# A change to a kernel

A Trainium2 kernel in Tile for eight cores. Each change is traced through the code before it is run; then its result is given, and at the end why.

## The inputs

From the reference program:

~~~python
D_MODEL = 1024
BATCH = 1
SEQ = 1024
DEPTH = 2
CTX_LEN = 256
GRID_W = 64
N_MIXERS = 3
MIXER_POOL = 0
MIXER_ATTN = 1
MIXER_RET = 2
POOL_WINDOWS = (2, 4, 8, 16)
POOL_GROUP = D_MODEL // 4
ATTN_HEADS = 8
ATTN_KV_HEADS = 2
ATTN_HEAD_DIM = D_MODEL // ATTN_HEADS
ATTN_GROUP = ATTN_HEADS // ATTN_KV_HEADS
Q_BLOCK = 128
ROPE_THETA = 10000.0
RET_HEADS = 4
RET_DK = D_MODEL // RET_HEADS
RET_DV = 2 * D_MODEL // RET_HEADS
RET_CHUNK = 128
D_FF = 2816
CONV_WIDTH = 3
EPS = 1e-6
kernel_name = 'hybrid_pool_gqa_retention_convffn_dit'
_drawn_inputs = setup_float32
def setup_float32(seed: int = 0) -> dict:
    key = jax.random.key(0)
    ks = jax.random.split(key, 22)
    n_pool, n_attn, n_ret = _layer_counts()
    d = D_MODEL
    def nrm(k, shape):
        return jax.random.normal(k, shape, jnp.float32)
    def w(k, shape, fan_in, gain=1.0):
        return nrm(k, shape) * (gain * fan_in ** -0.5)
    def ones_noise(k, shape):
        return 1.0 + 0.05 * nrm(k, shape)
    decay_base = jnp.asarray(np.log(2.0 ** (5 + np.arange(RET_HEADS)) - 1.0).astype(np.float32))
    return {
        'x': nrm(ks[0], (BATCH, SEQ, d)),
        'c': nrm(ks[1], (BATCH, d)),
        'ctx': nrm(ks[2], (BATCH, CTX_LEN, d)),
        'c_ctx': nrm(ks[3], (d,)),
        'ada_w': w(ks[4], (DEPTH, d, 6 * d), d, 0.5),
        'ada_b': 0.01 * nrm(ks[5], (DEPTH, 6 * d)),
        'norm_w': ones_noise(ks[6], (DEPTH, 2, d)),
        'pool_w': w(ks[7], (n_pool, 4, POOL_GROUP, POOL_GROUP), POOL_GROUP),
        'pool_b': 0.01 * nrm(ks[8], (n_pool, d)),
        'pool_scale': ones_noise(ks[9], (n_pool, d)),
        'attn_w_qkv': w(ks[10], (n_attn, d, (ATTN_HEADS + 2 * ATTN_KV_HEADS) * ATTN_HEAD_DIM), d),
        'attn_q_gain': ones_noise(ks[11], (n_attn, ATTN_HEAD_DIM)),
        'attn_k_gain': ones_noise(ks[12], (n_attn, ATTN_HEAD_DIM)),
        'attn_w_o': w(ks[13], (n_attn, ATTN_HEADS * ATTN_HEAD_DIM, d), ATTN_HEADS * ATTN_HEAD_DIM),
        'ret_w_in': w(ks[14], (n_ret, d, 2 * RET_HEADS * RET_DK + 2 * RET_HEADS * RET_DV), d),
        'ret_decay_logit': decay_base[None, None, :] + 0.1 * nrm(ks[15], (n_ret, 2, RET_HEADS)),
        'ret_gn_w': ones_noise(ks[16], (n_ret, RET_HEADS * RET_DV)),
        'ret_w_out': w(ks[17], (n_ret, RET_HEADS * RET_DV, d), RET_HEADS * RET_DV),
        'ffn_w_up': w(ks[18], (DEPTH, d, 2 * D_FF), d),
        'ffn_conv_w': w(ks[19], (DEPTH, CONV_WIDTH, 2 * D_FF), CONV_WIDTH),
        'ffn_conv_b': 0.01 * nrm(ks[20], (DEPTH, 2 * D_FF)),
        'ffn_w_down': w(ks[21], (DEPTH, D_FF, d), D_FF),
    }
def setup_float32(seed=0):
    import zlib
    import numpy as np
    out = dict(_drawn_inputs(seed))
    spreads = {}
    factors = {'ctx': 8.0,
     'c_ctx': 3.441,
     'ada_b': 3.839,
     'pool_b': 8.0,
     'pool_scale': 3.914,
     'attn_q_gain': 8.0,
     'attn_k_gain': 8.0,
     'ffn_conv_b': 8.0}
    for name, (base, spread) in spreads.items():
        noise = np.random.default_rng([zlib.crc32(name.encode()), seed]).standard_normal(out[name].shape)
        drawn = base * np.exp(spread * noise) if base else spread * noise
        out[name] = __import__('jax').numpy.asarray(drawn.astype(out[name].dtype))
    for name, factor in factors.items():
        out[name] = (out[name] * factor).astype(out[name].dtype)
    return out
def setup_inputs():
    return {k: jnp.asarray(v).astype(jnp.bfloat16) for k, v in setup_float32(0).items()}
~~~

## The kernel

This version passes the check below. Parts that the changes do not touch are left out, as marked.

~~~python
import numpy as np
import ml_dtypes
import concourse.bass as bass
from concourse import mybir
P = 128
D = 1024
KT = 8
R = 8
G8 = [list(range(8))]
FF = 2816
FS = FF // 8
MT = [(0, 128), (128, 128), (256, 96)]
EPS = 1e-6
# ... lines 14 to 16 left out
AX = mybir.AxisListType
BF = mybir.dt.bfloat16
# ... lines 19 to 40 left out
def _rope_tables():
# ... lines 42 to 49 left out
                out[r, p, 1, axis, 0, :] = -np.sin(ang)
                out[r, p, 1, axis, 1, :] = np.sin(ang)
    return out.reshape(R * P, 256)
def kernel(tc, ins, outs):
    nc = tc.nc
    x, ctx, out = ins["x"], ins["ctx"], outs[0]
    pt_d = nc.inline_tensor(_pool_tables(), name="pooltab")
    rp_d = nc.inline_tensor(_rope_tables(), name="ropetab")
# ... lines 58 to 64 stand in the diff
        wp = es.enter_context(tc.sbuf_pool(name="wp", bufs=1))
        wk = es.enter_context(tc.sbuf_pool(name="wk", bufs=1))
        ps = es.enter_context(tc.psum_pool(name="ps", bufs=1))
# ... lines 68 to 73 stand in the diff
        def bank(shape, dt=F32, at=None):
            if at is None:
                at = ring["banks"][ring["i"] % len(ring["banks"])]
                ring["i"] += 1
            nb[0] += 1
            return ps.tile(shape, dt, name=f"bk{nb[0]}", offset=2048 * at)
        sp, ac = nc.sync, nc.scalar
        def after(later, earlier):
            tc.add_manual_dep(later.ins, earlier.ins.name, mybir.DependencyInfo(mybir.DependencyClass.Sync, mybir.DependencyReason.DATA), reason="load order")
        rows_c = pre.tile([16, P], BF, name="rows_c")
        sp.dma_start(out=rows_c[0:8, :], in_=ins["c"][0].rearrange("(k p) -> k p", p=P))
        ac.dma_start(out=rows_c[8:16, :], in_=ins["c_ctx"].rearrange("(k p) -> k p", p=P))
        ident = cst.tile([P, P], BF, name="ident")
        ac.dma_start(out=ident[:], in_=id_d[:, :])
        wa0 = pre.tile([P, KT, 640], BF, name="wa0")
        for c0, cn in ((0, 384), (384, 256)):
# ... lines 90 to 100 left out
        sp.dma_start(out=rows1[0:96, :], in_=ins["ada_b"].rearrange("l (t p) -> (l t) p", p=P))
        sp.dma_start(out=rows1[96:128, :], in_=ins["norm_w"].rearrange("l j (t p) -> (l j t) p", p=P))
        rows2 = pre.tile([16, P], BF, name="rows2")
        sp.dma_start(out=rows2[0:8, :], in_=ins["pool_b"].rearrange("l (t p) -> (l t) p", p=P))
        sp.dma_start(out=rows2[8:16, :], in_=ins["pool_scale"].rearrange("l (t p) -> (l t) p", p=P))
# ... lines 106 to 108 left out
        sp.dma_start(out=pw[:], in_=ins["pool_w"][0].rearrange("g (k p) n -> p g k n", p=P))
        rowsv = pre.tile([16, FS], BF, name="rowsv")
        for av in range(2):
# ... lines 112 to 114 left out
        wdn = [wp.tile([P, 3, D], BF, name=f"wdn{l}") for l in range(2)]
        wqkv = wp.tile([P, KT, 1536], BF, tag="wq", name="wqkv")
        wo = wp.tile([P, KT, D], BF, tag="wo", name="wo")
        wa1 = wp.tile([P, KT, 768], BF, tag="wx", name="wa1")
        def load_up(l):
            r = []
            for av in range(2):
                r.append(sp.dma_start(
                    out=wup[l][:, :, av, :],
                    in_=ins["ffn_w_up"][l][:, bass.ds(pid_sp * FS + av * FF, FS)].rearrange("(k p) n -> p k n", p=P),
                ))
            return r
        def load_dn(l):
            return [
                sp.dma_start(
                    out=wdn[l][:, 0:2, :],
                    in_=ins["ffn_w_down"][l][bass.ds(pid_sp * FS, 256), :].rearrange("(i p) n -> p i n", p=P),
                ),
                sp.dma_start(out=wdn[l][0:96, 2, :], in_=ins["ffn_w_down"][l][bass.ds(pid_sp * FS + 256, 96), :]),
            ]
        ones = cst.tile([P, P], BF, name="ones")
# ... lines 136 to 147 left out
        def rsqrt(y, src, c1, c0, np_, n, tag):
            hv = wk.tile([P, 64], F32, tag="nr_h" + tag, bufs=2, name="hv")
            t = wk.tile([P, 64], F32, tag="nr_t" + tag, bufs=2, name="nt")
            w = wk.tile([P, 64], F32, tag="nr_w" + tag, bufs=2, name="nw")
            h_, t_, w_ = hv[0:np_, 0:n], t[0:np_, 0:n], w[0:np_, 0:n]
            nc.vector.tensor_scalar(h_, src, 0.5 * c1, 0.5 * c0, ALU.mult, ALU.add)
            nc.vector.tensor_scalar(y.bitcast(I32), h_.bitcast(I32), -0.5, float(0x5F3759DF - (1 << 22)), ALU.mult, ALU.add)
            nc.vector.tensor_tensor(t_, y, y, ALU.mult)
            nc.vector.tensor_tensor(t_, t_, h_, ALU.mult)
            nc.vector.scalar_tensor_tensor(w_, t_, 5.0 / 3.0, t_, ALU.subtract, ALU.mult)
            nc.vector.scalar_tensor_tensor(y, w_, 1.25, y, ALU.add, ALU.mult)
# ... lines 159 to 161 left out
        def gather(dst, src, pat, stream, sizes=None):
            with tc.collective(replica_groups=G8, shared_outs=[dst], sems=1, stream=stream) as cc:
                inc = cc.remote_dma_broadcast_einops(dst, src, remote_sem=cc.sems[0], repeat=pat, sizes=sizes)
                cc.wait_inc(cc.sems[0], inc, acquire=[dst])
        def alltoall(dst, src, pat, stream):
            with tc.collective(replica_groups=G8, shared_outs=[dst], sems=1, stream=stream) as cc:
                inc = cc.remote_dma_broadcast_einops(dst, src, remote_sem=cc.sems[0], rearrange=pat)
                cc.wait_inc(cc.sems[0], inc, acquire=[dst])
        def bc(ap2, n):
            return ap2.unsqueeze(2).to_broadcast([P, 8, n])
        def col(ap, b):
            return ap[:, :, 1 if b == 2 else 0]
# ... lines 174 to 182 left out
        def ada_mm(wa, nt, nm):
            pa = bank([P, nt, 2])
            for t in range(nt):
                for k in range(KT):
                    nc.tensor.matmul(pa[:, t, :], wa[:, k, t * P : (t + 1) * P], cT[:, :, k], start=(k == 0), stop=(k == KT - 1))
            mine = cst.tile([P, nt, 2], F32, name=nm + "m")
            return mine, nc.vector.tensor_copy(mine[:], pa[:])
# ... lines 190 to 196 left out
        BN = [64, 64, 32]
        hA = [pre.tile([P, 8, n], BF, name=f"hA{b}") for b, n in enumerate(BN)]
        xT = [cst.tile([P, 8, n], F32, name=f"xT{b}") for b, n in enumerate(BN)]
        pps = {}
# ... lines 201 to 218 left out
        ORDER = (2, 0, 1)
# ... lines 220 to 232 left out
        t2 = bank([P, 16], BF)
        nc.tensor.transpose(t2[:], rows2[:], ident[0:16, 0:16])
        nc.vector.tensor_copy(v2[:], t2[:])
        tv = bank([P, 3, 16], BF)
        for i, (f0, mp) in enumerate(MT):
# ... lines 238 to 243 left out
        def modA(eng, dst, scv, l, j):
            eng.scalar_tensor_tensor(dst, scv, 1.0, bc(nw15[:, 2 * l + j, :], 2), ALU.add, ALU.mult)
        m0 = cst.tile([P, 40, 2], F32, name="m0")
        A01 = cst.tile([P, 8, 2], F32, name="A01")
        nc.vector.tensor_tensor(m0[:], e0, v1[:, 8:48].unsqueeze(2).to_broadcast([P, 40, 2]), ALU.add)
        modA(nc.vector, A01[:], m0[:, 0:8, :], 0, 0)
        Gs = cst.tile([P, 8, 2], F32, name="Gs")
        Gb = cst.tile([P, 8, 2], F32, name="Gb")
        A02 = cst.tile([P, 8, 2], F32, name="A02")
        B02b = cst.tile([P, 8, 2], BF, name="B02b")
        g02 = cst.tile([P, 8, 2], F32, name="g02")
        nc.gpsimd.tensor_tensor(Gs[:], m0[:, 8:16, :], bc(v2[:, 8:16], 2), ALU.mult)
        nc.gpsimd.tensor_tensor(Gb[:], Gs[:], bc(v2[:, 0:8], 2), ALU.mult)
        def norm_sums(b, sq=None, dts=(0, 8)):
            n = BN[b]
            if sq is None:
# ... lines 260 to 315 stand in the diff
        def taps(l, q0, q1):
            return cvw[:].rearrange("p i (a e) -> p i a e", a=2)[:, :, :, q0:q1]
        def up_bias(l, Bb):
            pb = bank([P, 3, 2, 2])
            for i, (f0, mp) in enumerate(MT):
                for av in range(2):
                    for k in range(KT):
                        nc.tensor.matmul(pb[0:mp, i, av, :], wup[l][:, k, av, f0 : f0 + mp], Bb[:, k, :], start=(k == 0), stop=(k == KT - 1))
            bu = cst.tile([P, 3, 2, 2], F32, name=f"bu{l}")
            nc.vector.memset(bu[:, 2, :, :], 0.0)
            nc.vector.tensor_copy(bu[:, 0:2, :, :], pb[:, 0:2, :, :])
            nc.vector.tensor_copy(bu[0:96, 2, :, :], pb[0:96, 2, :, :])
            bc_ = cst.tile([P, 3, 2, 2], F32, name=f"bc{l}")
            nc.vector.tensor_tensor(bc_[:], bu[:], taps(l, 3 * l + 1, 3 * l + 2).to_broadcast([P, 3, 2, 2]), ALU.mult)
            nc.vector.tensor_tensor(bc_[:], bc_[:], taps(l, 6 + l, 7 + l).to_broadcast([P, 3, 2, 2]), ALU.add)
            return bu, bc_
# ... lines 332 to 347 stand in the diff
            ci = 1 if b == 2 else 0
            u, t0 = (uctx, 0) if b == 2 else (ulat, 512 * b)
            act = wk.tile([P, 3, nt], BF, tag=f"act{nt}", bufs=(2 if nt == 512 else 1), name="act")
            nc_ = [None]
            evs = []
            def finish_pair(i, mp, cv):
                tt = wk.tile([P, 512], BF, tag="tt", bufs=2, name="tt")
                nc.scalar.activation(tt[0:mp, 0:nv], cv[0], ACT.Tanh, scale=0.5)
                nc.gpsimd.tensor_tensor(cv[1], cv[0], cv[1], ALU.mult)
                nc.vector.scalar_tensor_tensor(act[0:mp, i, 0:nv], tt[0:mp, 0:nv], 1.0, cv[1], ALU.add, ALU.mult)
            pend = None
            for i, (f0, mp) in enumerate(MT):
                cv = []
                for av in range(2):
# ... lines 362 to 380 stand in the diff
            finish_pair(*pend)
            return act, evs
        def down(l, b, act, g, stream, dve=(3, 7), hooks={}, halves=False, late=0):
            n = BN[b]
            ci = 1 if b == 2 else 0
            rec = wk.tile([P, R, 8, n], BF, tag="ex", bufs=5, name="rec")
            part = wk.tile([P, R, 8, n], BF, tag="ex", bufs=5, name="part")
            pys = {}
# ... lines 389 to 397 stand in the diff
                    nc.vector.tensor_scalar(part[:, :, dt, :], py[:], g[:, dt, ci : ci + 1], None, ALU.mult)
                else:
                    nc.scalar.activation(part[:, :, dt, :], py[:], ACT.Copy, scale=g[:, dt, ci : ci + 1])
            pieces = ((0, 4), (4, 8)) if halves else ((0, 8),)
            with tc.collective(replica_groups=G8, shared_outs=[rec[:]], sems=len(pieces), stream=stream) as cc:
                waits = []
                for dt in range(8):
                    pys[dt] = bank([P, R, n])
# ... lines 406 to 416 left out
                    if dt + 1 == pieces[len(waits)][1]:
                        d0, d1 = pieces[len(waits)]
                        sem = cc.sems[len(waits)]
                        waits.append((sem, cc.remote_dma_broadcast_einops(rec[:, :, d0:d1, :], part[:, :, d0:d1, :], remote_sem=sem, rearrange="R p S d f -> S p R d f"), d0, d1))
                for sem, inc, d0, d1 in waits:
                    cc.wait_inc(sem, inc, acquire=[rec[:, :, d0:d1, :]])
            return rec
        def fold(b, rec, dts=(0, 8)):
# ... lines 425 to 472 stand in the diff
        A12 = cst.tile([P, 8, 2], F32, name="A12")
        for A_, c0, j in ((A11, 8, 0), (A12, 32, 1)):
            nc.gpsimd.tensor_scalar(A_[:], m1[:, c0 : c0 + 8, :], 1.0, None, ALU.add)
            nc.gpsimd.tensor_tensor(A_[:], A_[:], bc(nw15[:, 2 + j, :], 2), ALU.mult)
        g11 = m1[:, 16:24, :]
        B11 = m1[:, 0:8, :]
        B12b = cst.tile([P, 8, 2], BF, name="B12b")
        nc.gpsimd.tensor_copy(B12b[:], m1[:, 24:32, :])
        g12 = cst.tile([P, 8, 2], F32, name="g12")
        nc.gpsimd.tensor_scalar(g12[:], m1[:, 40:48, :], 0.5, None, ALU.mult)
        wup[1] = wp.tile([P, KT, 2, FS], BF, tag="wx", name="wup1")
        cosq = att.tile([P, 2, P], F32, name="cosq")
        sinq = att.tile([P, 2, P], F32, name="sinq")
        for w in range(2):
            nc.gpsimd.tensor_tensor(cosq[:, w, :], rope[:, 0, :], gains[:, w, :], ALU.mult)
            gs = gains[:, w, :].rearrange("p (a h f) -> p a h f", a=2, h=2)
            rsn = rope[:, 1, :].rearrange("p (a h f) -> p a h f", a=2, h=2)
# ... lines 490 to 495 stand in the diff
        kc = att.tile([P, 64], BF, name="kc")
        kcA = att.tile([P, R, 64], BF, name="kcA")
# ... lines 498 to 689 stand in the diff
            dn = 8 // nh
            d0 = h * dn
            c0, c1 = d0 * P, (d0 + dn) * P
            xb = wk.tile([P, 8, 64], BF, tag="xb", bufs=2, name="xb")
            nc.vector.tensor_tensor(xb[:, 0:dn, :], xT[b][:, d0 : d0 + dn, :], fold(b, rec, (d0, d0 + dn))[:], ALU.add)
            tf = bank([64, dn, P], BF)
            for dt in range(dn):
                nc.tensor.transpose(tf[:, dt, :], xb[:, dt, :], ident[:])
            nc.scalar.copy(fos[b][:, c0:c1], tf[:].rearrange("p a b -> p (a b)"))
        def final_out(b, h, nh, stream):
            dn = 8 // nh
# ... lines 701 to 708 stand in the diff
~~~

## The check

Each version is built for the chip and then run in the instruction-level simulator with its race detector on. The run must end, and the outputs must be finite and agree with the reference within bounds. A version can fail by a data race, a semaphore race, a deadlock, NaN or inf, wrong values, a read of memory that it has not written, or a refusal by the build. The simulator fills memory that was never written with NaN and refuses most reads of bytes that still belong to an earlier tile. Tile gives a tile its slot at its first write; tiles of one tag take their slots in the order in which the code first writes them, while other ready work may be reordered; a deadlock over slots is found when the kernel is built.

## Change 1, to the kernel above

~~~diff
--- before.py
+++ after.py
@@ -58,7 +58,7 @@
     id_d = nc.inline_tensor(np.eye(P, dtype=np.float32).astype(ml_dtypes.bfloat16), name="identtab")
     pid_sp = nc.sync.partition_id()
     pid_act = nc.scalar.partition_id()
-    from contextlib import ExitStack
+    from contextlib import ExitStack, contextmanager
     nb = [0]
     with ExitStack() as es:
         cst = es.enter_context(tc.sbuf_pool(name="cst", bufs=1))
@@ -68,6 +68,19 @@
         pre_es = es.enter_context(ExitStack())
         pre = pre_es.enter_context(tc.sbuf_pool(name="pre", bufs=1))
         pin = tc.keep_in_program_order
+        @contextmanager
+        def strict(*engines):
+            traced = nc.cur_bb.bb.instructions
+            start = len(traced)
+            yield
+            traced = nc.cur_bb.bb.instructions
+            prev = {}
+            for k, i in enumerate(traced):
+                if i.engine in engines:
+                    if k >= start and i.engine in prev:
+                        tc.add_manual_dep(i, prev[i.engine].name, mybir.DependencyInfo(mybir.DependencyClass.NoSync, mybir.DependencyReason.DATA), reason="program order")
+                    prev[i.engine] = i
+        PE_, DV_, AC_ = mybir.EngineType.PE, mybir.EngineType.DVE, mybir.EngineType.Activation
         ring = {"banks": list(range(8)), "i": 0}
         def set_ring(banks):
             ring["banks"], ring["i"] = banks, 0
@@ -260,56 +273,80 @@
                 sq = wk.tile([P, 8, 64], BF, tag="sq", bufs=2, name="sq")
             nc.scalar.activation(sq[:, dts[0] : dts[1], 0:n], xT[b][:, dts[0] : dts[1], :], ACT.Square)
             return sq
-        def norm_scale(b, A, sq, h, B=None, eng=None):
-            n = BN[b]
-            pss = bank([P, n])
+        def n_sums(b, A, sq, at=None):
+            n = BN[b]
+            pss = bank([P, n], at=at)
             for dt in range(8):
-                m_ = nc.tensor.matmul(pss[:], ones[:], sq[:, dt, 0:n], start=(dt == 0), stop=(dt == 7))
-                if dt == 0:
-                    pin(m_)
+                nc.tensor.matmul(pss[:], ones[:], sq[:, dt, 0:n], start=(dt == 0), stop=(dt == 7))
             xa = wk.tile([P, 8, 64], F32, tag="xa", bufs=2, name="xa")
             nc.gpsimd.tensor_tensor(xa[:, :, 0:n], xT[b][:], bc(col(A, b), n), ALU.mult)
+            return pss, xa
+        def n_chain(b, s_):
+            n = BN[b]
             rr = wk.tile([P, 64], F32, tag="rr", bufs=2, name="rr")
-            rsqrt(rr[:, 0:n], pss[:], 1.0 / D, EPS, P, n, "")
-            rb = rr[:, 0:n].unsqueeze(1).to_broadcast([P, 8, n])
+            rsqrt(rr[:, 0:n], s_[0][:], 1.0 / D, EPS, P, n, "")
+            return rr[:, 0:n].unsqueeze(1).to_broadcast([P, 8, n])
+        def n_fin(b, s_, rb, h, B=None, eng=None):
+            n = BN[b]
+            xa = s_[1]
             if B is None:
                 return nc.vector.tensor_tensor(h, xa[:, :, 0:n], rb, ALU.mult)
             nc.vector.tensor_tensor(xa[:, :, 0:n], xa[:, :, 0:n], rb, ALU.mult)
             return eng.tensor_tensor(h, xa[:, :, 0:n], bc(col(B, b), n), ALU.add)
-        def ag_block(b, A, stream):
-            n = BN[b]
-            ha = wk.tile([P, R, 8, n], BF, tag="ex", bufs=5, name="ha")
-            h = wk.tile([P, 8, n], BF, tag=f"h{n}", bufs=2, name="h")
-            ins_ = norm_scale(b, A, norm_sums(b), h[:])
-            gather(ha[:], h[:], "R p k f -> S p R k f", stream)
-            return ha, ins_
-        def pool2(b):
-            n = BN[b]
-            z = bank([P, 8, n])
+        def hbuf(b):
+            n = BN[b]
+            return wk.tile([P, 8, n], BF, tag=f"h{n}", bufs=2, name="h")
+        def exbuf(shape, name):
+            return wk.tile(shape, BF, tag="ex", bufs=5, name=name)
+        def pool_z(b, at):
+            n = BN[b]
+            z = bank([P, 8, n], at=at)
             for g in range(4):
                 for m in range(2):
                     for k in range(2):
                         nc.tensor.matmul(z[:, 2 * g + m, :], pw[:, g, k, m * P : (m + 1) * P], hA[b][:, 2 * g + k, :], start=(k == 0), stop=(k == 1))
+            return z
+        def pool_h(b):
+            nc.vector.tensor_tensor(hA[b][:], pps[b][:], bc(col(A01, b), BN[b]), ALU.mult)
+        def pool_b(b):
+            nc.gpsimd.tensor_tensor(xT[b][:], xT[b][:], bc(col(Gb, b), BN[b]), ALU.add)
+        def pool_s(b, z):
+            n = BN[b]
             tmp = wk.tile([P, 8, 64], F32, tag="tmp", bufs=2, name="tmp")
-            pin(nc.vector.tensor_tensor(tmp[:, :, 0:n], z[:], bc(col(Gs, b), n), ALU.mult))
-            nc.vector.tensor_tensor(xT[b][:], xT[b][:], tmp[:, :, 0:n], ALU.add)
-        has = {}
-        def poolA(b):
-            nc.vector.tensor_tensor(hA[b][:], pps[b][:], bc(col(A01, b), BN[b]), ALU.mult)
-        poolA(2)
-        for b in ORDER:
-            nc.gpsimd.tensor_tensor(xT[b][:], xT[b][:], bc(col(Gb, b), BN[b]), ALU.add)
-            if b == 2:
-                modA(nc.vector, A02[:], m0[:, 24:32, :], 0, 1)
-                poolA(0)
-        nc.gpsimd.tensor_copy(B02b[:], m0[:, 16:24, :])
-        nc.gpsimd.tensor_scalar(g02[:], m0[:, 32:40, :], 0.5, None, ALU.mult)
-        for j, b in enumerate(ORDER):
-            set_ring([0, 1])
-            pool2(b)
-            has[b], ev_h = ag_block(b, A02, f"h{b}")
-            if b == 0:
-                pin(nc.vector.tensor_tensor(hA[1][:], pps[1][:], bc(col(A01, 1), BN[1]), ALU.mult))
+            nc.vector.tensor_tensor(tmp[:, :, 0:n], z[:], bc(col(Gs, b), n), ALU.mult)
+            return tmp
+        def pool_x(b, tmp):
+            nc.vector.tensor_tensor(xT[b][:], xT[b][:], tmp[:, :, 0 : BN[b]], ALU.add)
+        has = {b: exbuf([P, R, 8, BN[b]], "ha") for b in ORDER}
+        h2, h0, h1_ = hbuf(2), hbuf(0), hbuf(1)
+        def ag(b, h):
+            gather(has[b][:], h[:], "R p k f -> S p R k f", f"h{b}")
+        with strict(PE_, DV_, AC_):
+            pool_h(2)
+            z2 = pool_z(2, 0)
+            pool_h(0)
+            z0 = pool_z(0, 1)
+            pool_b(2)
+            pool_b(0)
+            t2 = pool_s(2, z2)
+            pool_x(2, t2)
+            modA(nc.vector, A02[:], m0[:, 24:32, :], 0, 1)
+            sq2 = norm_sums(2)
+            tmp0 = pool_s(0, z0)
+            s2 = n_sums(2, A02, sq2, 2)
+            nc.gpsimd.tensor_copy(B02b[:], m0[:, 16:24, :])
+            rb = n_chain(2, s2)
+            n_fin(2, s2, rb, h2[:])
+            ag(2, h2)
+            pool_x(0, tmp0)
+            sq0 = norm_sums(0)
+            pool_h(1)
+            s0 = n_sums(0, A02, sq0, 3)
+            rb = n_chain(0, s0)
+            n_fin(0, s0, rb, h0[:])
+            ag(0, h0)
+            pool_b(1)
+            nc.gpsimd.tensor_scalar(g02[:], m0[:, 32:40, :], 0.5, None, ALU.mult)
         def convcol(l, q, av, i, mp):
             c0 = 8 * av + (3 * l + q if q < 3 else 6 + l)
             return cvw[0:mp, i, c0 : c0 + 1]
@@ -332,16 +369,18 @@
         def patch(l, act):
             pr = wk.tile([P, 3, 2, 3], F32, tag="pt_p", bufs=1, name="pt_p")
             uv = ulat[:].rearrange("p (i a) t -> p i a t", a=2)[:, :, :, 511:514]
-            nc.vector.tensor_tensor(pr[:], uv, taps(l, 3 * l, 3 * l + 3), ALU.mult)
+            pin(nc.vector.tensor_tensor(pr[:], uv, taps(l, 3 * l, 3 * l + 3), ALU.mult))
             r = wk.tile([P, 3, 2], F32, tag="pt_r", bufs=1, name="pt_r")
-            nc.vector.tensor_reduce(r[:], pr[:], AX.X, ALU.add)
-            nc.vector.tensor_tensor(r[:], r[:], taps(l, 6 + l, 7 + l).squeeze(3), ALU.add)
+            pin(nc.vector.tensor_reduce(r[:], pr[:], AX.X, ALU.add))
+            pin(nc.vector.tensor_tensor(r[:], r[:], taps(l, 6 + l, 7 + l).squeeze(3), ALU.add))
+            yield
             t = wk.tile([P, 3], F32, tag="pt_t", bufs=1, name="pt_t")
-            nc.scalar.activation(t[:], r[:, :, 0], ACT.Tanh, scale=0.5)
-            nc.gpsimd.tensor_tensor(r[:, :, 1], r[:, :, 0], r[:, :, 1], ALU.mult)
-            nc.gpsimd.tensor_scalar(t[:], t[:], 1.0, None, ALU.add)
-            nc.gpsimd.tensor_tensor(act[:, :, 511], t[:], r[:, :, 1], ALU.mult)
-        def up(l, b, ha, bu, hook=None):
+            pin(nc.scalar.activation(t[:], r[:, :, 0], ACT.Tanh, scale=0.5))
+            yield
+            pin(nc.vector.tensor_tensor(r[:, :, 1], r[:, :, 0], r[:, :, 1], ALU.mult))
+            pin(nc.vector.scalar_tensor_tensor(act[:, :, 511], t[:], 1.0, r[:, :, 1], ALU.add, ALU.mult))
+            yield
+        def up(l, b, ha, bu, hook=None, mid={}):
             n = BN[b]
             nt = n * R
             nv = 511 if b == 0 else nt
@@ -362,19 +401,24 @@
                     pu = bank([P, R, n])
                     for k in range(KT):
                         nc.tensor.matmul(pu[0:mp], wup[l][:, k, av, f0 : f0 + mp], ha[:, :, k, :], start=(k == 0), stop=(k == KT - 1))
-                    if callable(bu):
-                        bu = bu()
+                    if (i, av) in mid:
+                        mid[(i, av)]()
                     pf = pu[0:mp].rearrange("p r f -> p (r f)")
                     uu = u[0:mp, 2 * i + av, :]
                     evs.append(nc.scalar.activation(uu[:, 1 + t0 : 1 + t0 + nt], pf, ACT.Identity, bias=bu[0][0:mp, i, av, ci : ci + 1]))
+                    last = hook if i == 2 and av == 1 else None
+                    if last:
+                        next(last)
                     c = wk.tile([P, 512], BF, tag=f"cv{av}", bufs=2, name="cv")
                     o = c[0:mp, 0:nv]
                     nc.scalar.activation(o, pf[:, 0:nv], ACT.Identity, bias=bu[1][0:mp, i, av, ci : ci + 1], scale=convcol(l, 1, av, i, mp))
                     if pend is not None and av == 0:
                         finish_pair(*pend)
-                    if i == 2 and av == 1 and hook:
-                        hook()
+                    if last:
+                        next(last)
                     nc.vector.scalar_tensor_tensor(o, uu[:, t0 : t0 + nv], convcol(l, 0, av, i, mp), o, ALU.mult, ALU.add)
+                    if last:
+                        next(last)
                     nc.vector.scalar_tensor_tensor(o, uu[:, t0 + 2 : t0 + 2 + nv], convcol(l, 2, av, i, mp), o, ALU.mult, ALU.add)
                     cv.append(o)
                 pend = (i, mp, cv)
@@ -389,9 +433,7 @@
             def mm(dt, c0, c1):
                 py = pys[dt][:].rearrange("p r f -> p (r f)")
                 for i, (f0, mp) in enumerate(MT):
-                    m_ = nc.tensor.matmul(py[:, c0:c1], wdn[l][0:mp, i, dt * P : (dt + 1) * P], act[0:mp, i, c0:c1], start=(i == 0), stop=(i == 2), skip_group_check=bool(late))
-                    if i == 0:
-                        pin(m_)
+                    nc.tensor.matmul(py[:, c0:c1], wdn[l][0:mp, i, dt * P : (dt + 1) * P], act[0:mp, i, c0:c1], start=(i == 0), stop=(i == 2), skip_group_check=bool(late))
             def evac(dt):
                 py = pys[dt]
                 if dt in dve:
@@ -425,48 +467,56 @@
             d0, d1 = dts
             psum = bank([P, d1 - d0, BN[b]])
             for r in range(R):
-                m_ = nc.tensor.matmul(psum[:], ident[:], rec[:, r, d0:d1, :], start=(r == 0), stop=(r == R - 1))
-                if r == 0:
-                    pin(m_)
+                nc.tensor.matmul(psum[:], ident[:], rec[:, r, d0:d1, :], start=(r == 0), stop=(r == R - 1))
             return psum
         def fold_add(b, rec, dts=(0, 8)):
             x_ = xT[b][:, dts[0] : dts[1], :]
             nc.vector.tensor_tensor(x_, x_, fold(b, rec, dts)[:], ALU.add)
-        set_ring(list(range(8)))
-        keep = {}
-        def bias0():
-            keep["bu0"] = up_bias(0, B02b)
-            return keep["bu0"]
+        set_ring([0, 1, 2, 3, 4, 5])
+        st = {}
+        def b1_sums():
+            st["s1"] = n_sums(1, A02, st["sq1"], 6)
+            rb = n_chain(1, st["s1"])
+            n_fin(1, st["s1"], rb, h1_[:])
+            ag(1, h1_)
+        with strict(PE_, DV_, AC_):
+            bu0 = up_bias(0, B02b)
+            z1 = pool_z(1, 6)
+            tmp1 = pool_s(1, z1)
+            pool_x(1, tmp1)
+            st["sq1"] = norm_sums(1)
+        with strict(PE_):
+            act2, ev2 = up(0, 2, has[2], bu0, mid={(0, 1): b1_sums})
         pre_es.close()
         att = es.enter_context(tc.sbuf_pool(name="att", bufs=1, reuse_waits="tile"))
-        act2, ev2 = up(0, 2, has[2], bias0)
+        set_ring(list(range(8)))
         for d in load_dn(0):
-            after(d, ev2[2])
-        l1 = sp.dma_start(out=wa1[:], in_=ins["ada_w"][1][:, bass.ds(pid_sp * 768, 768)].rearrange("(k p) n -> p k n", p=P))
-        after(l1, ev2[4])
+            after(d, ev2[4])
         rope = att.tile([P, 2, P], F32, name="rope")
         gains = att.tile([P, 2, P], BF, name="gains")
-        bu0 = keep["bu0"]
-        act0, ev0 = up(0, 0, has[0], bu0)
+        with strict(PE_):
+            act0, ev0 = up(0, 0, has[0], bu0)
+        l1 = sp.dma_start(out=wa1[:], in_=ins["ada_w"][1][:, bass.ds(pid_sp * 768, 768)].rearrange("(k p) n -> p k n", p=P))
+        after(l1, ev0[0])
         for d in (
             sp.dma_start(out=rope[:], in_=rp_d[bass.ds(pid_sp * P, P), :].rearrange("p (a b) -> p a b", a=2)),
             sp.dma_start(out=gains[:, 0, :], in_=ins["attn_q_gain"][:, :].to_broadcast([P, P])),
             sp.dma_start(out=gains[:, 1, :], in_=ins["attn_k_gain"][:, :].to_broadcast([P, P])),
         ):
-            after(d, ev0[0])
+            after(d, ev0[1])
         for j in (2, 0, 1):
             d = sp.dma_start(out=wqkv[:, :, 512 * j : 512 * j + 512], in_=ins["attn_w_qkv"][0][:, 512 * j : 512 * j + 512].rearrange("(k p) n -> p k n", p=P))
             after(d, ev0[{2: 1, 0: 3, 1: 5}[j]])
-        m_1, _ = ada_mm(wa1, 6, "a1")
         e1t = cst.tile([P, R, 6, 2], F32, name="a1e")
-        gather(e1t[:], m_1[:], "R p t c -> S p R t c", "g0")
+        def ada1():
+            m_1, _ = ada_mm(wa1, 6, "a1")
+            gather(e1t[:], m_1[:], "R p t c -> S p R t c", "g0")
+        with strict(PE_):
+            act1, ev1 = up(0, 1, has[1], bu0, hook=patch(0, act0), mid={(0, 0): ada1})
         e1 = e1t[:].rearrange("p r t c -> p (r t) c")
-        act1, ev1 = up(0, 1, has[1], bu0, hook=lambda: patch(0, act0))
         for j in range(2):
             l2 = sp.dma_start(out=wo[:, :, 512 * j : 512 * j + 512], in_=ins["attn_w_o"][0][:, 512 * j : 512 * j + 512].rearrange("(k p) n -> p k n", p=P))
             after(l2, ev1[2 * j])
-        rec2 = down(0, 2, act2, g02, "r2", dve=())
-        rec0 = down(0, 0, act0, g02, "r0", dve=())
         m1 = cst.tile([P, 48, 2], F32, name="m1")
         nc.gpsimd.tensor_tensor(m1[:], e1, v1[:, 48:96].unsqueeze(2).to_broadcast([P, 48, 2]), ALU.add)
         A11 = cst.tile([P, 8, 2], F32, name="A11")
@@ -490,6 +540,10 @@
             so = sinq[:, w, :].rearrange("p (a h f) -> p a h f", a=2, h=2)
             for hf in range(2):
                 nc.gpsimd.tensor_tensor(so[:, :, hf, :], rsn[:, :, hf, :], gs[:, :, 1 - hf, :], ALU.mult)
+        identf = att.tile([P, P], F32, name="identf")
+        nc.gpsimd.tensor_copy(identf[:], ident[:])
+        onesf = att.tile([P, P], F32, name="onesf")
+        nc.gpsimd.memset(onesf[:], 1.0)
         h1 = att.tile([P, 8, 128], BF, name="h1")
         h1c = att.tile([P, 8, 32], BF, name="h1c")
         kvl = att.tile([P, 512], BF, name="kvl")
@@ -498,192 +552,212 @@
         vc = att.tile([32, 256], BF, name="vc")
         vcA = att.tile([P, 2, 256], BF, name="vcA")
         qT = att.tile([P, 2, 8, 64], BF, name="qT")
-        st = {}
-        def ctx_fold():
-            fold_add(2, rec2)
-            st["sqc"] = norm_sums(2)
-        def ctx_norm():
-            norm_scale(2, A11, st["sqc"], h1c[:], B11, nc.gpsimd)
-        def lat_fold():
-            fold_add(0, rec0)
-            st["sq0"] = norm_sums(0)
-        rec1 = down(0, 1, act1, g02, "r1", dve=(2, 6), hooks={0: ctx_fold, 3: ctx_norm, 6: lat_fold}, halves=True)
-        def qknorm(pq, np_, nh, w, roped, scale):
+        def q_sums(pq, np_, nh):
             sq = att.tile([P, P], F32, tag="qsq", bufs=1, name="qsq")
             s = att.tile([P, 8], F32, tag="qs", bufs=2, name="qs")
             for h in range(nh):
                 nc.scalar.activation(sq[0:np_, :], pq[:, h * P : (h + 1) * P], ACT.Square, accum_out=s[0:np_, h : h + 1])
             pw_rsqrt(s[0:np_, 4 : 4 + nh], s[0:np_, 0:nh], P * EPS, np_, nh)
+            return s
+        def q_rope(pq, np_, nh, w, roped):
             t = att.tile([P, 512], F32, tag="qt", bufs=2, name="qt")
-            o = att.tile([P, 512], BF, tag="qo", bufs=2, name="qo")
             tv = t[0:np_, 0 : nh * P].rearrange("p (h f) -> p h f", h=nh)
             pv = pq.rearrange("p (h f) -> p h f", h=nh)
-            if roped:
-                nc.vector.tensor_tensor(tv, pv, cosq[0:np_, w, :].unsqueeze(1).to_broadcast([np_, nh, P]), ALU.mult)
-                t2 = att.tile([P, 512], F32, tag="qt2", bufs=1, name="qt2")
-                p5 = pq.rearrange("p (h a z f) -> p h a z f", h=nh, a=2, z=2)
-                t5 = t2[0:np_, 0 : nh * P].rearrange("p (h a z f) -> p h a z f", h=nh, a=2, z=2)
-                s4 = sinq[0:np_, w, :].rearrange("p (a z f) -> p a z f", a=2, z=2)
-                for hf in range(2):
-                    nc.vector.tensor_tensor(t5[:, :, :, hf, :], p5[:, :, :, 1 - hf, :], s4[:, :, hf, :].unsqueeze(1).to_broadcast([np_, nh, 2, 32]), ALU.mult)
-                nc.vector.tensor_tensor(t[0:np_, 0 : nh * P], t[0:np_, 0 : nh * P], t2[0:np_, 0 : nh * P], ALU.add)
-            else:
+            if not roped:
                 nc.vector.tensor_tensor(tv, pv, gains[0:np_, w, :].unsqueeze(1).to_broadcast([np_, nh, P]), ALU.mult)
+                return tv
+            nc.vector.tensor_tensor(tv, pv, cosq[0:np_, w, :].unsqueeze(1).to_broadcast([np_, nh, P]), ALU.mult)
+            t2 = att.tile([P, 512], F32, tag="qt2", bufs=1, name="qt2")
+            p5 = pq.rearrange("p (h a z f) -> p h a z f", h=nh, a=2, z=2)
+            t5 = t2[0:np_, 0 : nh * P].rearrange("p (h a z f) -> p h a z f", h=nh, a=2, z=2)
+            s4 = sinq[0:np_, w, :].rearrange("p (a z f) -> p a z f", a=2, z=2)
+            for hf in range(2):
+                nc.vector.tensor_tensor(t5[:, :, :, hf, :], p5[:, :, :, 1 - hf, :], s4[:, :, hf, :].unsqueeze(1).to_broadcast([np_, nh, 2, 32]), ALU.mult)
+            nc.vector.tensor_tensor(t[0:np_, 0 : nh * P], t[0:np_, 0 : nh * P], t2[0:np_, 0 : nh * P], ALU.add)
+            return tv
+        def q_out(tv, s, np_, nh, scale):
+            o = att.tile([P, 512], BF, tag="qo", bufs=2, name="qo")
             nc.vector.scalar_tensor_tensor(o[0:np_, 0 : nh * P].rearrange("p (h f) -> p h f", h=nh), tv, scale, s[0:np_, 4 : 4 + nh].unsqueeze(2).to_broadcast([np_, nh, P]), ALU.mult, ALU.mult)
             return o
         def proj(h, np_, j):
             p = bank([np_, 512])
             for k in range(KT):
-                m_ = nc.tensor.matmul(p[:], h[:, k, :], wqkv[:, k, 512 * j : 512 * j + 512], start=(k == 0), stop=(k == KT - 1))
-                if k == 0:
-                    pin(m_)
+                nc.tensor.matmul(p[:], h[:, k, :], wqkv[:, k, 512 * j : 512 * j + 512], start=(k == 0), stop=(k == KT - 1))
             return p
         def headT(o, np_, nh):
             t = bank([P, nh, np_], BF)
             for h in range(nh):
-                m_ = nc.tensor.transpose(t[:, h, :], o[0:np_, h * P : (h + 1) * P], ident[0:np_, 0:np_])
-                if h == 0:
-                    pin(m_)
+                nc.tensor.transpose(t[:, h, :], o[0:np_, h * P : (h + 1) * P], ident[0:np_, 0:np_])
             return t
-        def warm(n):
-            p = bank([P, 512])
+        def warm(n, at=None):
+            p = bank([P, 512], at=at)
             for k in range(n):
-                m_ = nc.tensor.matmul(p[:], ident[:], wqkv[:, k % KT, 0:512], start=True, stop=True)
-                if k == 0:
-                    pin(m_)
+                nc.tensor.matmul(p[:], ident[:], wqkv[:, k % KT, 0:512], start=True, stop=True)
+        def ctx_fold():
+            fold_add(2, rec2)
+            st["sqc"] = norm_sums(2)
+        def ctx_norm():
+            s_ = n_sums(2, A11, st["sqc"])
+            n_fin(2, s_, n_chain(2, s_), h1c[:], B11, nc.gpsimd)
         RP = float(P) ** 0.5
-        norm_scale(0, A11, st["sq0"], h1[:, :, 0:64], B11, nc.gpsimd)
-        pkc = proj(h1c, 32, 2)
-        kco = qknorm(pkc[:, 0:256], 32, 2, 1, False, RP)
-        nc.scalar.copy(vc[:], pkc[:, 256:512])
-        kvA = wk.tile([P, R, 512], BF, tag="ex", bufs=5, name="kvA")
-        fold_add(1, rec1, (0, 4))
-        sq1 = norm_sums(1, None, (0, 4))
-        fold_add(1, rec1, (4, 8))
-        norm_sums(1, sq1, (4, 8))
-        tk = headT(kco, 32, 2)
-        nc.vector.tensor_copy(kc[:], tk[:].rearrange("p a b -> p (a b)"))
-        with tc.collective(replica_groups=G8, shared_outs=[kcA[:], vcA[:]], sems=1, stream="h1") as cc:
-            i1 = cc.remote_dma_broadcast_einops(vcA[:], vc[:], remote_sem=cc.sems[0], repeat="R (a p) f -> S (R p) a f", sizes={"a": 2, "p": 16})
-            i2 = cc.remote_dma_broadcast_einops(kcA[:], kc[:], remote_sem=cc.sems[0], repeat="R p f -> S p R f")
-            cc.wait_inc(cc.sems[0], i1 + i2, acquire=[kcA[:], vcA[:]])
-        norm_scale(1, A11, sq1, h1[:, :, 64:128], B11, nc.vector)
-        warm(8)
-        pkv = proj(h1, P, 2)
-        ko = qknorm(pkv[:, 0:256], P, 2, 1, True, RP)
-        nc.scalar.copy(kvl[:, 256:512], pkv[:, 256:512])
-        pq = [proj(h1, P, 0)]
-        tk = headT(ko, P, 2)
-        nc.vector.tensor_copy(kvl[:, 0:256], tk[:].rearrange("p a b -> p (a b)"))
-        gather(kvA[:], kvl[:], "R p f -> S p R f", "h0")
-        pq.append(proj(h1, P, 1))
-        def qfinish(j):
-            qo = qknorm(pq[j][:], P, 4, 0, True, 1.0)
-            tq = headT(qo, P, 4)
-            nc.scalar.copy(qT[:, 0, 4 * j : 4 * j + 4, :], tq[:, :, 0:64])
-            nc.scalar.copy(qT[:, 1, 4 * j : 4 * j + 4, :], tq[:, :, 64:128])
-        set_ring([6, 7])
-        qfinish(0)
-        warm(6)
+        kvA = None
+        with strict(PE_, DV_, AC_):
+            rec2 = down(0, 2, act2, g02, "r2", dve=())
+            rec0 = down(0, 0, act0, g02, "r0", dve=())
+            rec1 = down(0, 1, act1, g02, "r1", dve=(2, 6), hooks={0: ctx_fold, 3: ctx_norm}, halves=True)
+            kvA = exbuf([P, R, 512], "kvA")
+            fold_add(0, rec0)
+            sq0 = norm_sums(0)
+            fold_add(1, rec1, (0, 4))
+            sq1 = norm_sums(1, None, (0, 4))
+            pkc = proj(h1c, 32, 2)
+            s0 = n_sums(0, A11, sq0)
+            rb0 = n_chain(0, s0)
+            sc = q_sums(pkc[:, 0:256], 32, 2)
+            nc.scalar.copy(vc[:], pkc[:, 256:512])
+            fold_add(1, rec1, (4, 8))
+            norm_sums(1, sq1, (4, 8))
+            n_fin(0, s0, rb0, h1[:, :, 0:64], B11, nc.gpsimd)
+            tvc = q_rope(pkc[:, 0:256], 32, 2, 1, False)
+            s1 = n_sums(1, A11, sq1)
+            warm(6)
+            rb1 = n_chain(1, s1)
+            n_fin(1, s1, rb1, h1[:, :, 64:128], B11, nc.vector)
+            kco = q_out(tvc, sc, 32, 2, RP)
+            pkv = proj(h1, P, 2)
+            tk = headT(kco, 32, 2)
+            nc.vector.tensor_copy(kc[:], tk[:].rearrange("p a b -> p (a b)"))
+            with tc.collective(replica_groups=G8, shared_outs=[kcA[:], vcA[:]], sems=1, stream="h1") as cc:
+                i1 = cc.remote_dma_broadcast_einops(vcA[:], vc[:], remote_sem=cc.sems[0], repeat="R (a p) f -> S (R p) a f", sizes={"a": 2, "p": 16})
+                i2 = cc.remote_dma_broadcast_einops(kcA[:], kc[:], remote_sem=cc.sems[0], repeat="R p f -> S p R f")
+                cc.wait_inc(cc.sems[0], i1 + i2, acquire=[kcA[:], vcA[:]])
+            pq = [proj(h1, P, 0)]
+            s = q_sums(pkv[:, 0:256], P, 2)
+            nc.scalar.copy(kvl[:, 256:512], pkv[:, 256:512])
+            ko = q_out(q_rope(pkv[:, 0:256], P, 2, 1, True), s, P, 2, RP)
+            tk = headT(ko, P, 2)
+            nc.vector.tensor_copy(kvl[:, 0:256], tk[:].rearrange("p a b -> p (a b)"))
+            gather(kvA[:], kvl[:], "R p f -> S p R f", "h0")
+            pq.append(proj(h1, P, 1))
+            set_ring([6, 7])
+            for j in range(2):
+                s = q_sums(pq[j][:], P, 4)
+                qo = q_out(q_rope(pq[j][:], P, 4, 0, True), s, P, 4, 1.0)
+                if j == 1:
+                    warm(4, 0)
+                tq = headT(qo, P, 4)
+                nc.scalar.copy(qT[:, 0, 4 * j : 4 * j + 4, :], tq[:, :, 0:64])
+                nc.scalar.copy(qT[:, 1, 4 * j : 4 * j + 4, :], tq[:, :, 64:128])
         units = [(b, kv, hp) for b in range(2) for kv in range(2) for hp in range(2)]
         U = [dict() for _ in units]
+        NA = 6
         def scores(n):
             b, kv, hp = units[n]
             nb[0] += 1
-            S = ps.tile([P, 1280], F32, name=f"S{n}", offset=6144 * (n % 2))
-            lat, cx = 0, 1024
+            S = ps.tile([P, 1536], F32, name=f"S{n}", offset=6144 * (n % 2))
             lq = qT[:, b, 4 * kv + 2 * hp : 4 * kv + 2 * hp + 2, :].rearrange("p h f -> p (h f)")
             for a_ in range(2):
                 c0 = kv * 32 + a_ * 16
-                m_ = nc.tensor.matmul(S[:, cx + a_ * P : cx + a_ * P + P].rearrange("p (r t) -> p r t", r=R), lq, kcA[:, :, c0 : c0 + 16], start=True, stop=True)
-                if a_ == 0:
-                    pin(m_)
+                nc.tensor.matmul(S[:, 1024 + a_ * P : 1024 + a_ * P + P].rearrange("p (r t) -> p r t", r=R), lq, kcA[:, :, c0 : c0 + 16], start=True, stop=True)
             for j in range(2):
-                nc.tensor.matmul(S[:, lat + 512 * j : lat + 512 * j + 512].rearrange("p (r t) -> p r t", r=4), lq, kvA[:, 4 * j : 4 * j + 4, kv * P : (kv + 1) * P], start=True, stop=True)
+                nc.tensor.matmul(S[:, 512 * j : 512 * j + 512].rearrange("p (r t) -> p r t", r=4), lq, kvA[:, 4 * j : 4 * j + 4, kv * P : (kv + 1) * P], start=True, stop=True)
             mx = att.tile([P, 4], F32, tag="mx", bufs=3, name="mx")
-            ev = nc.vector.tensor_reduce(mx[:, 0:1], S[:], AX.X, ALU.max, negate=True)
-            U[n].update(S=S, mx=mx, lat=lat, cx=cx)
+            ev = nc.vector.tensor_reduce(mx[:, 0:1], S[:, 0:1280], AX.X, ALU.max, negate=True)
+            U[n].update(S=S, mx=mx)
             return ev
         def expo(n):
             u = U[n]
-            pr = att.tile([P, 1280], BF, tag="pr", bufs=3, name="pr")
-            nc.scalar.activation(pr[:], u["S"][:], ACT.Exp, bias=u["mx"][:, 0:1], accum_out=u["mx"][:, 1:2])
+            pr = att.tile([P, 1280], BF, tag="pr", bufs=2, name="pr")
+            nc.scalar.activation(pr[:], u["S"][:, 0:1280], ACT.Exp, bias=u["mx"][:, 0:1], accum_out=u["mx"][:, 1:2])
             u["pr"] = pr
-        def normal(n):
+        def recip(n):
             u = U[n]
             nc.vector.reciprocal(u["mx"][:, 2:3], u["mx"][:, 1:2])
-            nc.gpsimd.tensor_scalar(u["pr"][:], u["pr"][:], u["mx"][:, 2:3], None, ALU.mult)
-        NA = 7
+            dg = att.tile([P, P], F32, tag="dg", bufs=2, name="dg")
+            nc.gpsimd.tensor_scalar(dg[:], identf[:], u["mx"][:, 2:3], None, ALU.mult)
+            u["dg"] = dg
         def transp(n):
             u = U[n]
             pT = att.tile([P, 10, P], BF, tag="pT", bufs=2, name="pT")
             pa = bank([P, NA, P], BF, at=6)
-            m = bank([P, 2 * P + (10 - NA) * P], BF, at=7)
-            tt = [pa[:, t, :] for t in range(NA)] + [m[:, (2 + t) * P : (3 + t) * P] for t in range(10 - NA)]
-            order = list(range(NA, 10)) + list(range(NA))
-            for t in order:
-                m_ = nc.tensor.transpose(tt[t], u["pr"][:, t * P : (t + 1) * P], ident[:])
-                if t == NA:
-                    pin(m_)
-            nc.scalar.copy(pT[:, NA:10, :].rearrange("p a b -> p (a b)"), m[:, 2 * P :])
+            pb = u["S"][:, 1280:1536].bitcast(BF)
+            for t in range(NA, 10):
+                nc.tensor.transpose(pb[:, (t - NA) * P : (t - NA + 1) * P], u["pr"][:, t * P : (t + 1) * P], ident[:])
+            for t in range(NA):
+                nc.tensor.transpose(pa[:, t, :], u["pr"][:, t * P : (t + 1) * P], ident[:])
+            nc.scalar.copy(pT[:, NA:10, :].rearrange("p a b -> p (a b)"), pb[:, 0 : (10 - NA) * P])
             nc.vector.tensor_copy(pT[:, 0:NA, :], pa[:])
-            u.update(pT=pT, m=m)
+            u["pT"] = pT
         def pv(n):
             u = U[n]
             b, kv, hp = units[n]
-            po = u["m"][:, 0 : 2 * P].bitcast(F32)
+            pob = bank([P, 2, P], at=7)
+            nc.tensor.matmul(pob[:, 1, :], onesf[:], u["dg"][:], start=True, stop=True)
             for q, kt in enumerate(list(range(NA, 10)) + list(range(NA))):
                 lv = kvA[:, kt, 256 + kv * P : 256 + (kv + 1) * P] if kt < 8 else vcA[:, kt - 8, kv * P : (kv + 1) * P]
-                m_ = nc.tensor.matmul(po, lv, u["pT"][:, kt, :], start=(q == 0), stop=(q == 9))
-                if q == 0:
-                    pin(m_)
-            nc.scalar.copy(oTs[b][:, 4 * kv + 2 * hp : 4 * kv + 2 * hp + 2, :].rearrange("p h f -> p (h f)"), po)
-        def oproj(b):
+                nc.tensor.matmul(pob[:, 0, :], lv, u["pT"][:, kt, :], start=(q == 0), stop=(q == 9))
+            u["po"] = pob
+        def outn(n):
+            u = U[n]
+            b, kv, hp = units[n]
+            rc = att.tile([P, P], F32, tag="rc", bufs=1, name="rc")
+            nc.scalar.copy(rc[:], u["po"][:, 1, :])
+            nc.vector.tensor_tensor(oTs[b][:, 4 * kv + 2 * hp : 4 * kv + 2 * hp + 2, :].rearrange("p h f -> p (h f)"), u["po"][:, 0, :], rc[:], ALU.mult)
+        def oproj(b, at):
             oT = oTs[b]
-            py = bank([P, 8, 64])
+            py = bank([P, 8, 64], at=at)
             for dt in range(8):
                 for h in range(8):
-                    m_ = nc.tensor.matmul(py[:, dt, :], wo[:, h, dt * P : (dt + 1) * P], oT[:, h, :], start=(h == 0), stop=(h == 7))
-                    if dt == 0 and h == 0:
-                        pin(m_)
+                    nc.tensor.matmul(py[:, dt, :], wo[:, h, dt * P : (dt + 1) * P], oT[:, h, :], start=(h == 0), stop=(h == 7))
+            return py
+        def oadd(b, py):
             tmp = wk.tile([P, 8, 64], F32, tag="tmp", bufs=2, name="tmp")
             nc.vector.tensor_tensor(tmp[:], py[:], bc(col(g11, b), 64), ALU.mult)
             nc.vector.tensor_tensor(xT[b][:], xT[b][:], tmp[:], ALU.add)
         oTs = [att.tile([P, 8, 64], BF, name=f"oT{b}") for b in range(2)]
-        has = [None, None]
-        ev_s = scores(0)
+        has = [exbuf([P, R, 8, 64], "ha") for b in range(2)]
+        h0, h1_ = hbuf(0), hbuf(1)
+        with strict(PE_, DV_, AC_):
+            ev_s = scores(0)
+            expo(0)
+            scores(1)
+            recip(0)
+            for n in range(8):
+                transp(n)
+                if n < 7:
+                    expo(n + 1)
+                if n > 0:
+                    outn(n - 1)
+                if n < 6:
+                    scores(n + 2)
+                if n == 4:
+                    py = oproj(0, 6)
+                    oadd(0, py)
+                    sq0 = norm_sums(0)
+                pv(n)
+                if n < 7:
+                    recip(n + 1)
+                if n == 5:
+                    s0 = n_sums(0, A12, sq0, 6)
+                    rb = n_chain(0, s0)
+                    n_fin(0, s0, rb, h0[:])
+                    ag(0, h0)
+            outn(7)
+            py = oproj(1, 0)
+            oadd(1, py)
+            sq1 = norm_sums(1)
+            set_ring([2])
+            bu1 = up_bias(1, B12b)
+            s1 = n_sums(1, A12, sq1, 1)
+            rb = n_chain(1, s1)
+            n_fin(1, s1, rb, h1_[:])
+            ag(1, h1_)
         for d in load_up(1) + load_dn(1):
             after(d, ev_s)
-        expo(0)
-        normal(0)
-        qfinish(1)
-        scores(1)
-        for n in range(8):
-            if n < 7:
-                expo(n + 1)
-            transp(n)
-            if n < 7:
-                normal(n + 1)
-            if n < 6:
-                scores(n + 2)
-            pv(n)
-            if n == 4:
-                set_ring([6])
-                oproj(0)
-            if n == 5:
-                has[0] = ag_block(0, A12, "h0")[0]
-        ha1 = wk.tile([P, R, 8, 64], BF, tag="ex", bufs=5, name="ha")
-        set_ring([0, 1, 2])
-        oproj(1)
-        sq1 = norm_sums(1)
-        h = wk.tile([P, 8, 64], BF, tag="h64", bufs=2, name="h")
-        norm_scale(1, A12, sq1, h[:])
-        gather(ha1[:], h[:], "R p k f -> S p R k f", "h1")
-        bu1 = up_bias(1, B12b)
         set_ring(list(range(8)))
-        act0, _ = up(1, 0, has[0], bu1)
-        act1, _ = up(1, 1, ha1, bu1, hook=lambda: patch(1, act0))
-        rec0 = down(1, 0, act0, g12, "r0", dve=(), late=4)
+        with strict(PE_):
+            act0, _ = up(1, 0, has[0], bu1)
+            act1, _ = up(1, 1, has[1], bu1, hook=patch(1, act0))
         fins = [wp.tile([64, R, D], BF, tag=("wq", "wo")[b], name="fin") for b in range(2)]
         fos = [wk.tile([64, D], BF, tag="xa", bufs=2, name="fo") for b in range(2)]
         def final_rows(b, rec, h, nh):
@@ -701,8 +775,11 @@
             c0, c1 = h * dn * P, (h + 1) * dn * P
             gather(fins[b][:, :, c0:c1], fos[b][:, c0:c1], "R p f -> S p R f", stream)
             sp.dma_start(out=out[0, 512 * b : 512 * b + 512, c0:c1].rearrange("(r p) f -> p r f", p=64), in_=fins[b][:, :, c0:c1])
-        rec1 = down(1, 1, act1, g12, "r1", dve=(1, 3, 5, 7), halves=True, hooks={6: lambda: final_rows(0, rec0, 0, 1)})
-        final_out(0, 0, 1, "h0")
-        for h in range(2):
-            final_rows(1, rec1, h, 2)
-            final_out(1, h, 2, f"f{h}")
+        with strict(PE_, DV_, AC_, mybir.EngineType.Pool):
+            rec0 = down(1, 0, act0, g12, "r0", dve=(), late=4)
+            rec1 = down(1, 1, act1, g12, "r1", dve=(1, 3, 5, 7), halves=True)
+            final_rows(0, rec0, 0, 1)
+            final_out(0, 0, 1, "h0")
+            for h in range(2):
+                final_rows(1, rec1, h, 2)
+                final_out(1, h, 2, f"f{h}")
~~~

### Trace

1. Hunks, in the diff's order.
   - Imports `contextmanager`.
   - Adds `strict`: NoSync edges between consecutive traced instructions of the named engines.
   - First block: the norm and pool helpers are split up. PSUM banks 0 to 3 are named, tags `ex`, `h32`, `h64`, `xa`, `tmp` and `sq` are used, and the order becomes explicit.
   - `patch` becomes a generator with three yields. `up` gains `mid` and loses the callable `bu`.
   - `down` and `fold` lose their pins.
   - First FFN: `up_bias(0)` and `up(0, 2)` move before `pre_es.close()`, and block 1's pool moves down next to them. The `wa1` load and `ada_mm` move.
   - `identf` and `onesf` are added to `att`.
   - Attention: S grows to 1536 columns, `dg`, `rc` and bank 7's `pob` appear, `pr` goes to 2 slots, and the loop is reordered. The layer-1 norms and `up_bias(1, B12b)` enter one strict block.
   - Layer 1's loads keep their text, `for d in load_up(1) + load_dn(1):`. The tail becomes strict, Pool included.

2. `strict`. Each edge runs from `traced[k]` to the preceding instruction on that engine, so edges only point backward in traced order. The question is whether such edges can close a cycle. One appears only if some instruction needs a later-traced one, for example a slot freed by a later-coded reader. That makes trace order the thing to check below.

3. First block banks: `z2` bank 0, `z0` bank 1, `s2` bank 2, `s0` bank 3, with `z1` and `s1` at 6 later. `pool_s(2)` frees `z2`. `z1` is read by `pool_s(1)` before `n_sums(1, ..., 6)` is traced in `b1_sums`. Could `pps[1]` sit in bank 2 and be read only by the later `pool_h(1)`? Lines 201 to 218, which place `pps`, are left out, so nothing rests on this.

4. Block 1's data: `pool_b(1)` adds Gb, then `pool_x(1, tmp1)` follows, then `norm_sums(1)`. `tmp` has 2 slots: tmp2 is finished at `pool_x(2)`, tmp0 at `pool_x(0)`, so tmp1 finds one. `hA[1]` in `pre` is read by `pool_z(1, 6)` before `pre_es.close()`. This closes.

5. `patch`: does the generator run out? It yields three times and `up` calls `next(last)` three times, at i=2, av=1. The first call follows the last `evs.append`, so all six `ulat` slices have columns 511 to 513. The final product is (t+1)·r1, as before.

6. Tag `ex`, 5 slots. In order: ha2, ha0, ha1, rec2 and part2 fill five. rec0 and part0 take slots freed by `up(0, 2)` and `up(0, 0)`, and the third pair those of ha1 and part2. kvA takes rec2's after `ctx_fold`. All the releases are coded earlier.

7. Attention ring from `set_ring(list(range(8)))` before `up(0, 0)`: 6 banks, then 7 with `ada1`, then 8, 8 and 8 plus 2 in the three downs, index 39. So fold 0 is bank 7, half fold 0, pkc 1, s0 2, second half 3, s1 4, warm 5, pkv 6, headT 7, pq0 0, headT 1, pq1 2. `warm(4, 0)` at j=1 lands on pq0's bank after pq0's readers of j=0. `scores(0)` takes banks 0 to 2 after pq1's readers. No later-coded reader is needed.

8. Attention loop. S is 1536·4 = 6144 bytes, three banks, at 0 or 6144. `pb` is columns 1280 to 1536 as BF, 512 elements, exactly 4 transposes. At n=0 `scores(2)` follows `transp(0)`, whose copy is S0's last reader. At n=4 `outn(3)` completes `oTs[0]`, then `oproj(0, 6)` reuses bank 6 after pa4's copy. At n=7 `outn(6)` precedes `pv(7)` on bank 7.

9. `pob`: the matmul of `onesf` and `dg` is F32 by F32 and gives the reciprocal per column. The PV group's start then clears the bank's bits; the Trainium skill's PSUM page says bits are cleared, not data, so `pob[:, 1, :]` survives. `outn` reads one PSUM operand plus `rc` in SBUF, legal for VectorE. `onesf` and `identf` are written by GpSimd before use.

10. Moved reads in the same block: who writes what `up_bias(1, B12b)` reads? Its matmul reads `wup[l][:, k, av, f0 : f0 + mp]` with l=1. `B12b` is copied earlier from m1. `wup[1] = wp.tile([P, KT, 2, FS], BF, tag="wx", name="wup1")` only names a tile. Its writer is `load_up(1)`, through `out=wup[l][:, :, av, :]`.

11. Where is `load_up(1)` called? In the old text the loop stood directly after `ev_s = scores(0)` and well before `bu1 = up_bias(1, B12b)`. In the new text the added block runs from `ev_s = scores(0)` through `bu1 = up_bias(1, B12b)` to `ag(1, h1_)`, and the unchanged line `for d in load_up(1) + load_dn(1):` follows it. Between the tile's naming and this block all lines are printed or in the diff, and none loads `wup[1]`. Earlier left-out lines cannot write it, since the tile did not exist.

12. First trip: i=0, av=0, k=0 reads `wup1[:, 0, 0, 0:128]` with no earlier write. Dependencies follow trace order, so the later DMA becomes a write after that read, not its producer. `after(d, ev_s)` orders the loads after the score reduce and does nothing for the matmul. The tile gets its slot only at its first write, the tag's one slot having been `wa1`'s. The read thus touches a tile that holds nothing, over bytes that belonged to `wa1`. All 48 matmuls of `up_bias(1)` share this, on every schedule.

13. Remaining places: `wdn[1]` is first read in `down(1, ...)`, after the loads. In the tail, `final_rows(0)` writes `fos[0]` before `fos[1]`, and Pool's edges follow trace order. Neither adds a fault.

14. The certain fault is the read of `wup[1]` before its load is coded. Bank placement of `pps` is only an unseen possibility. The forecast is a read of memory never written, or still another tile's, met in `up_bias(1, B12b)`; a refusal or cycle at build for the slotless tile is the lesser alternative.

Verdict before the run: it reads memory that it has not written, or goes out of bounds (chance of passing: 4 in 100).

### Result

The version read memory that it had not written, or went out of bounds.

~~~text
concourse.bass_interp.WorkerFailure: Worker process crashed during simulation: 1 (exit code 1), 2 (exit code 1), 3 (exit code 1), 5 (exit code 1), 6 (exit code 1), 8 (exit code 1)
Worker 1 raised RuntimeError: Attempt to read data for sbuf tensor wup1_936 (id: 128) accessed memory that's potentially conflicting with
- wa1_147 (line 131, id: 22)
(The other workers' errors are in this exception's `raised`, and on stderr.)
~~~

## Trying a fix

Steps 10 to 12 found this fault. Worker 1's message names the reader's tile, `wup1_936` (id 128), and the earlier owner of those bytes, `wa1_147` (line 131, id 22). The loads must be coded before `up_bias(1, B12b)`; directly after `scores(0)` restores their old place.

~~~diff
--- before.py
+++ after.py
@@ -720,4 +720,6 @@
         with strict(PE_, DV_, AC_):
             ev_s = scores(0)
+            for d in load_up(1) + load_dn(1):
+                after(d, ev_s)
             expo(0)
             scores(1)
@@ -753,6 +755,4 @@
             n_fin(1, s1, rb, h1_[:])
             ag(1, h1_)
-        for d in load_up(1) + load_dn(1):
-            after(d, ev_s)
         set_ring(list(range(8)))
         with strict(PE_):
~~~

The DMAs now produce `wup[1]` before its first matmul. The slot's previous tile, `wa1`, has its last reader in `ada1`, coded far earlier, so no slot cycle arises. The loads are issued from sync, which that `strict` does not name. No tile or bank is added. The remaining risk is a second fault in layer 1's `up`, `down` or the strict tail with Pool, which the crash may have hidden; the slot order there looks sound. Chance of passing: 88 in 100.

The patched version passed the check.

The pass confirms that coding the loads before `up_bias(1, B12b)` cures the fault, and that the layer-1 `up`, `down` and strict tail feared in the forecast hold in the simulator; the patched version was not run on a chip. Each load keeps its one manual dependency, on `ev_s`, so no order is added beyond the missing one, and nothing of the change is given up. The code shows no other place to mend.

## Why change 1 failed

Tile takes order from the code, so a load coded after its reader becomes a write that follows the read, not its producer. That comes from how Tile builds dependencies in program order. Before the change, the position of the load loop directly after `ev_s = scores(0)` protected these matmuls.

A chip would be harmed (not run): by the code, the matmuls would multiply leftover bytes, likely `ada_w` weights, into `bu1`, and both layer-1 `up` calls would use that bias.

The trace in hindsight. Steps 11 and 12 decided the case, and both hold.

The counts hold as well: 3·2·8 = 48 matmuls in step 12; 6+7+8+8+8+2 = 39 banks in step 7, so fold 0 is bank 7; 1536·4 = 6144 bytes in step 8.

Step 14's lesser alternative, a build refusal or cycle, is settled: the build ended and the workers ran. Step 3 left the `pps` placement open on left-out lines. The patched version keeps those banks and passed, which settles that doubt.

To carry over. When a change wraps or moves code into a new block, find for each tile read there the lines that write the bytes it reads, and check that these writes are still coded before the read; a manual dependency to some other instruction does not replace that order.
